# A change to a kernel

A Trainium2 kernel in raw Bass. Each change is traced through the code before it is run; then its result is given, and at the end why.

## The inputs

From the reference program:

~~~python
D_MODEL = 2048
BATCH = 1
SEQ = 256
DEPTH = 2
N_MIXERS = 4
RMS_EPS = 1e-6
ROPE_BASE = 10000.0
QBLOCK = 128
CHUNK = 128
POS_OFFSET_MAX = 1024
MLA_HEADS = 16
MLA_Q_RANK = 512
MLA_KV_RANK = 512
MLA_NOPE = 128
MLA_ROPE = 64
MLA_V = 128
SB_HEADS = 16
SB_HEAD_DIM = D_MODEL // SB_HEADS
SSD_D_INNER = 2 * D_MODEL
SSD_HEAD_DIM = 64
SSD_HEADS = SSD_D_INNER // SSD_HEAD_DIM
SSD_GROUPS = 8
SSD_STATE = 128
SSD_CONV = 4
SSD_CONV_CH = SSD_D_INNER + 2 * SSD_GROUPS * SSD_STATE
SSD_IN_DIM = SSD_D_INNER + SSD_CONV_CH + SSD_HEADS
RET_HEADS = 8
RET_QK_DIM = D_MODEL // RET_HEADS
RET_V_DIM = 2 * D_MODEL // RET_HEADS
RET_IN_DIM = 2 * RET_HEADS * RET_QK_DIM + 2 * RET_HEADS * RET_V_DIM
FFN_HIDDEN = 5632
FFN_CONV = 3
kernel_name = "hybrid_interleaved_mla_sb_ssd_ret"
~~~

The reference program's inputs, by name, type and shape:

~~~text
x: float32 [1, 256, 2048]
positions: int32 [1, 256]
norm_mix: float32 [2, 2048]
norm_ffn: float32 [2, 2048]
norm_final: float32 [2048]
mla_wq_a: float32 [1, 2048, 512]
mla_q_norm: float32 [1, 512]
mla_wq_b: float32 [1, 512, 3072]
mla_wkv_a: float32 [1, 2048, 576]
mla_kv_norm: float32 [1, 512]
mla_wkv_b: float32 [1, 512, 4096]
mla_wo: float32 [1, 2048, 2048]
sb_wqkv: float32 [1, 2048, 6144]
sb_wo: float32 [1, 2048, 2048]
ssd_w_in: float32 [0, 2048, 10304]
ssd_conv_w: float32 [0, 4, 6144]
ssd_conv_b: float32 [0, 6144]
ssd_dt_bias: float32 [0, 64]
ssd_a_log: float32 [0, 64]
ssd_d: float32 [0, 64]
ssd_norm: float32 [0, 4096]
ssd_w_out: float32 [0, 4096, 2048]
ret_w_in: float32 [0, 2048, 12288]
ret_wo: float32 [0, 4096, 2048]
ffn_w_up: float32 [2, 2048, 11264]
ffn_conv_w: float32 [2, 3, 11264]
ffn_conv_b: float32 [2, 11264]
ffn_w_down: float32 [2, 5632, 2048]
~~~

## The kernel

This version passes the check below. Parts that the changes do not touch are left out, as marked.

~~~python
from contextlib import ExitStack
import numpy as np
import concourse.bass as bass
from concourse import mybir
F32 = mybir.dt.float32
F32R = mybir.dt.float32r
I32 = mybir.dt.int32
ALU = mybir.AluOpType
ACT = mybir.ActivationFunctionType
AX_X = mybir.AxisListType.X
P = 128
D = 2048
T = 256
KT = D // P
HEADS = 16
RANK = 512
RT = RANK // P
NOPE, ROPE, VD = 128, 64, 128
QD = NOPE + ROPE
HIDDEN = 5632
FT = HIDDEN // P
UP_PAIRS = FT // 2
EPS = 1e-6
MLA_SCALE = float(QD) ** -0.5
# ... lines 25 to 29 left out
PAIRS = KT // 2
U_QA = 0
U_KVA = U_QA + 4
U_KPE = U_KVA + 4
U_HEADS = U_KPE + 1
# ... lines 35 to 44 left out
G_HEADS = 5
# ... lines 46 to 53 left out
N_MIX0, N_Q, N_KV, N_FFN0, N_MIX1, N_FFN1, N_FINAL = range(7)
SQUARES = (8, 10, 12, 20, 28, 36, 44)
V_NORMS = 8
C_MIX = (0, 16)
C_FFN = (32, 48)
C_FINAL, C_Q, C_KV = 64, 80, 84
VROWS = 88
# ... lines 61 to 65 left out
class Tally:
    def __init__(self):
        self.base, self.n = 0, 0
    def up(self):
        self.n += 1
        return 1
    @property
    def now(self):
        return self.base + self.n
    def enter(self, i, per):
        self.before, self.per = self.base + self.n, per
# ... lines 77 to 80 left out
def first(s, k):
    return isinstance(s, int) and s == k
PLAIN, QUERY, ROTARY_KEY = range(3)
# ... lines 84 to 94 left out
def unit_kind(n):
    return ROTARY_KEY if n == U_KPE else QUERY if U_HEADS <= n < U_WO0 and (n - U_HEADS) % 2 == 0 else PLAIN
def bcast(ap, n):
    return ap.unsqueeze(1).broadcast_to([ap.shape[0], n, ap.shape[1]])
def build(nc, t, out):
    ctx = ExitStack()
    with ctx:
        def sem(name):
            return ctx.enter_context(nc.semaphore(name))
        def sb(name, shape, dt=F32, where=ctx):
            return where.enter_context(nc.sbuf_tensor(name, shape, dt))
# ... lines 106 to 110 left out
        lin = sb("lin", [P, 2, 2, T])
        cv = sb("cv", [P, 2, 2, T])
        acc = sb("acc", [P, 2, T])
        sq = sb("sq", [P, 2, T])
        rstd = sb("rstd", [P, T])
        var = sb("var", [P, T])
        tmp = sb("tmp", [P, T])
# ... lines 118 to 124 stand in the diff
        xtok = sb("xtok", [P, 2, D], F32, early)
        vrows = sb("vrows", [VROWS, 9, P], F32, early)
        early.close()
        o_mla = sb("o_mla", [P, HEADS, 2 * T], F32R, mla)
        qx = sb("qx", [P, RT, 2 * T], F32R, mla)
        kvx = sb("kvx", [P, RT, 2 * T], F32R, mla)
        lat = sb("lat", [P, 2, RT, T], F32, mla)
        qn = sb("qn", [P, 2, 2, T], F32, mla)
        qpe = sb("qpe", [P, 2, T], F32, mla)
        kv = sb("kv", [P, 2, 2, 2, T], F32, mla)
# ... lines 135 to 137 left out
        kpe = sb("kpe", [P, 2, T], F32, mla)
        turn = sb("turn", [P, P], F32, mla)
        add_mask = sb("add_mask", [P, 3 * P], F32, mla)
        cos = sb("cos", [P, T], F32, mla)
        sin = sb("sin", [P, T], F32, mla)
        ru = sb("ru", [P, T], F32, mla)
        rs = sb("rs", [P, T], F32, mla)
# ... lines 145 to 151 left out
        for layer in range(2):
            part = ExitStack()
# ... lines 154 to 166 left out
                nones = sb("nones", [P, P], F32, st)
                st.close()
        last = ExitStack()
        ytok = sb("ytok", [P, 2, D], F32, last)
# ... lines 171 to 177 stand in the diff
        used = sem("used")
        sub = sem("sub")
        staged = sem("staged")
        bank_free = sem("bank_free")
        lin_used = sem("lin_used")
        x_new = sem("x_new")
        h_hi, h_lo = sem("h_hi"), sem("h_lo")
# ... lines 185 to 192 stand in the diff
        scores, biased, expd, probs = sem("scores"), sem("biased"), sem("expd"), sem("probs")
        probs_t, probs_tc = sem("probs_t"), sem("probs_tc")
        o_ps, o_hi, o_free = sem("o_ps"), sem("o_hi"), sem("o_free")
        z_ps, z_log, z_keep, z_cum = sem("z_ps"), sem("z_log"), sem("z_keep"), sem("z_cum")
        a_exp, a_ready = sem("a_exp"), sem("a_ready")
        scaled, conv0, convd, silud = sem("scaled"), sem("conv0"), sem("convd"), sem("silud")
        act_ready, hid_hi, hid_lo = sem("act_ready"), sem("hid_hi"), sem("hid_lo")
        y_scaled, y_t, y_even, y_odd = sem("y_scaled"), sem("y_t"), sem("y_even"), sem("y_odd")
        dve_step, act_step, pool_step = sem("dve_step"), sem("act_step"), sem("pool_step")
# ... lines 202 to 211 left out
        def _(sp):
            def load(n, slot, src, k, width, fresh=False):
                if not fresh:
                    sp.wait_ge(split_lo, 2 * n - 2 * RAW_SLOTS + 2)
                sp.dma_start(raw[:, slot, 0:k * width].rearrange("p (k n) -> p k n", k=k), src
                             ).then_inc(landed[slot], 16)
            def load_pair(n, base, w, col, sizes):
                k0 = 0
# ... lines 220 to 242 stand in the diff
            with sp.Fori(0, STEPS // 2) as i:
                for half in range(2):
                    n = U_HEADS + 4 * i + 2 * half
                    s = 2 * i + half
                    load(n, (U_HEADS + 2 * half) % RAW_SLOTS, w_qb[:, :, bass.ds(s * (2 * QD), 2 * QD)], RT, 2 * QD)
                    load(n + 1, (U_HEADS + 2 * half + 1) % RAW_SLOTS,
                         w_kvb[:, :, bass.ds(s * (4 * P), 4 * P)], RT, 4 * P)
            for l in range(2):
                if l == 1:
                    with sp.Fori(0, STEPS // 2) as i:
                        for half in range(2):
                            for part in range(3):
                                j = 6 * half + 2 * part
# ... lines 256 to 271 left out
            for q in range(4):
                sp.wait_ge(y_even, q + 1)
                sp.wait_ge(y_odd, q + 1)
                sp.dma_start(out_v[:, :, q * 512:(q + 1) * 512], ytok[:, :, q * 512:(q + 1) * 512]
                             ).then_inc(y_out, 16)
            sp.wait_ge(y_out, 64)
        @block.gpsimd
        def _(pool):
            step = Tally()
            g = nc.gpsimd
            g.memset(ident[:, :], 0.0).then_inc(pool_step, step.up())
            pool.wait_ge(pool_step, step.now)
# ... lines 284 to 290 stand in the diff
                pool.wait_ge(ready, count)
                g.tensor_tensor(sq[:, :, :], src, src, ALU.mult).then_inc(pool_step, step.up())
                pool.wait_ge(pool_step, step.now)
                g.tensor_tensor(acc[:, :, :], acc[:, :, :], sq[:, :, :], ALU.add).then_inc(squares, 1)
            def after_squares(count):
                pool.wait_ge(squares, count)
            def restart(norm):
                pool.wait_ge(ssq, norm + 1)
                g.memset(acc[:, :, :], 0.0).then_inc(pool_step, step.up())
                pool.wait_ge(pool_step, step.now)
            for r in range(PAIRS):
                if r:
                    after_squares(r)
                square(x[:, 2 * r:2 * r + 2, :], x_new, r + 1)
            g.memset(turn[:, :], 0.0).then_inc(pool_step, step.up())
            for q, (sign, off) in enumerate(((-1.0, -32), (1.0, 0))):
                pool.wait_ge(pool_step, step.now)
                part = turn[:, :].rearrange("p (b x c) -> p b x c", b=2, x=2)[:, :, q, :]
                g.affine_select(out=part, in_=part, compare_op=ALU.not_equal, fill=sign, base=off,
                                pattern=[[-64, 2], [-1, 32]], channel_multiplier=1).then_inc(consts, 1)
            g.memset(add_mask[:, :], 0.0).then_inc(pool_step, step.up())
            pool.wait_ge(pool_step, step.now)
            for b in (0, 2):
                g.affine_select(out=add_mask[:, b * P:(b + 1) * P], in_=add_mask[:, b * P:(b + 1) * P],
                                compare_op=ALU.is_ge, fill=MASKED, base=0, pattern=[[-1, P]],
                                channel_multiplier=1).then_inc(consts, 1)
            for m, norm in ((0, N_MIX0), (1, N_Q)):
                restart(norm)
# ... lines 319 to 325 stand in the diff
                    g.memset(ntri[:, :], -1.0).then_inc(pool_step, step.up())
                    g.memset(strict[:, :], 1.0).then_inc(pool_step, step.up())
                    g.memset(nones[:, :], -1.0).then_inc(sb_consts, 1)
                    pool.wait_ge(pool_step, step.now)
# ... lines 330 to 335 left out
                    for head in range(HEADS):
                        pool.wait_ge(a_exp, head + 1)
                        part = sa[:, head % 2, :].rearrange("p (b c) -> p b c", b=3)[:, 0:3:2, :]
                        g.affine_select(out=part, in_=part, compare_op=ALU.is_gt, fill=0.0, base=0,
# ... lines 340 to 346 left out
        def _(pe):
# ... lines 348 to 351 left out
            def half_unit(n, parity, pair, src, k0, half, ready=None, whole=False):
                pe.wait_ge(split_lo, 2 * n + (2 if whole else half + 1))
                for k in range(4 * half, 4 * half + 4):
                    if ready is not None and (k0 + k) % 2 == 0:
                        pe.wait_ge(ready[0], ready[1] + (k0 + k) // 2)
                    for m in range(2):
                        c = k * 2 * P + m * P
                        ins = tile(2 * pair + m, src, k0 + k, w_hi[:, parity, c:c + P],
                                   w_lo[:, parity, c:c + P], k0 + k == 0)
                ins.then_inc(used, 2 if whole else 1)
            def unit(n, parity, pair, src, k0, nk, ready=None):
                for half in range(nk // 4):
                    half_unit(n, parity, pair, src, k0, half, ready, whole=nk == 4)
            def free(g, fresh=False):
                if not fresh:
                    pe.wait_ge(bank_free, g)
            def sum_squares(norm):
                pe.wait_ge(squares, SQUARES[norm])
                if norm in (N_Q, N_KV):
# ... lines 371 to 402 stand in the diff
            for k in range(KT):
                if k == KT // 2:
                    pe.wait_ge(split_lo, 2 * n + 2)
# ... lines 406 to 419 stand in the diff
                                                  kv[:, par, j, 1, tt * P:(tt + 1) * P], ident[:, :])
                ins.then_inc(v_t, 1)
                pe.wait_ge(pe_ready, a + 2)
                for j in range(2):
                    for tt in range(2):
                        keys = (tt + 1) * P
                        c = tt * P
                        mm(ps[:, 4 + j, c:c + keys], qn[:, par, j, c:c + P], kv[:, par, j, 0, 0:keys],
                           start=True, stop=False)
                        ins = mm(ps[:, 4 + j, c:c + keys], qpe[:, par, c:c + P], kpe[:, j, 0:keys],
                                 start=False, stop=True)
                    ins.then_inc(scores, 1)
            def mla_turn(a, j):
                pe.wait_ge(probs, 2 * a + j + 1)
                for b in range(3):
                    ins = nc.tensor.transpose(ps[:, 4 + j, b * P:(b + 1) * P], sc[:, j, b * P:(b + 1) * P],
                                              ident[:, :])
                ins.then_inc(probs_t, 1)
            def attend(a, w, values, ready, per):
                pe.wait_ge(v_tok, a + 1)
                pe.wait_ge(o_free, a + 1)
                for j in range(2):
# ... lines 442 to 444 left out
                    ins = mm(ps[:, 7, j * T + P:(j + 1) * T], values[:, 2 * j + 1, :], w[:, j, T:3 * P],
                             start=False, stop=True, skip_group_check=True)
                ins.then_inc(o_ps, 1)
            def mla_step(s, half, before):
                n, g = U_HEADS + 2 * s, G_HEADS + 4 * s
                pq, pk = (U_HEADS + 2 * half) % 2, (U_HEADS + 2 * half + 1) % 2
                b0 = (G_HEADS % 2) * 2
                if first(s, 0):
                    pe.wait_ge(lat_lo, 1)
                free(g)
                pe.wait_ge(split_lo, 2 * n + 1)
                for j in range(2):
                    for k in range(RT):
                        c = (2 * k + j) * P
                        last = tile(b0 + j, qx, k, w_hi[:, pq, c:c + P], w_lo[:, pq, c:c + P], k == 0)
# ... lines 460 to 465 stand in the diff
                    c = slice(HALF + k * P, HALF + (k + 1) * P)
                    last = tile(2 - b0, qx, k, w_hi[:, pq, c], w_lo[:, pq, c], k == 0)
                last.then_inc(used, 2)
                if first(s, 0):
                    pe.wait_ge(lat_lo, 2)
                pe.wait_ge(split_lo, 2 * n + 4)
                for j in range(2):
                    free(g + 2 + j)
                    for m in range(2):
                        for k in range(RT):
                            c = k * 4 * P + (2 * j + m) * P
                            last = tile((b0, 2 - b0)[j] + m, kvx, k, w_hi[:, pk, c:c + P],
# ... lines 478 to 483 left out
                    else:
                        last.then_inc(used, 2)
# ... lines 486 to 518 left out
                    attend(a, pt, vtok, (probs_tc, 2 * a + 1), 1)
            def up_step(l, i, head):
                for j in range(2):
                    free(G_UP[l] + 2 * i + j)
                    for half in range(2):
# ... lines 524 to 530 stand in the diff
                with pe.Fori(1, UP_PAIRS) as i:
                    up_step(l, i, False)
            def down(l):
                with pe.Fori(0, PAIRS // 2) as i:
                    for j in range(2):
# ... lines 536 to 541 left out
            def sb_scores(s, par):
                pe.wait_ge(lin_used, 3 * s + 3)
                for j in range(2):
                    for tt in range(2):
                        ins = nc.tensor.transpose(ps[:, 6, (2 * j + tt) * P:(2 * j + tt + 1) * P],
                                                  sq_v[:, par, j, tt * P:(tt + 1) * P], ident[:, :])
                ins.then_inc(v_t, 1)
# ... lines 549 to 561 left out
                       skip_group_check=True).then_inc(z_cum, 1)
            def sb_step(s, half, before, head=False):
                for part in range(3):
                    free(G_SB + 3 * s + part)
                    for u in range(2):
# ... lines 567 to 573 stand in the diff
                            sb_scores(s - 1, 1 - half)
                        if before and part == 1 and u == 0:
                            sb_cumulate(s - 1)
                        if before and part == 1 and u == 1:
                            attend(STEPS + s - 1, sa, svtok, (a_ready, 2 * (s - 1) + 1), 1)
# ... lines 579 to 586 left out
            def sb():
                sb_step(0, 0, False, head=True)
                with pe.Fori(0, STEPS // 2 - 1) as i:
                    sb_step(2 * i + 1, 1, True)
                    sb_step(2 * i + 2, 0, True)
                sb_step(STEPS - 1, 1, True)
# ... lines 593 to 600 left out
            for r in range(PAIRS):
                pe.wait_ge(y_scaled, r + 1)
                for tt in range(2):
                    for k in range(2):
                        ins = nc.tensor.transpose(ps[:, r, (2 * tt + k) * P:(2 * tt + k + 1) * P],
# ... lines 606 to 608 left out
        def _(act):
            step = Tally()
            f = nc.scalar.activation
            def split(n, base, kind=PLAIN):
                for half in range(2):
                    if half == 0:
                        act.wait_ge(landed[base % RAW_SLOTS], landed_count(n, base))
                    if not (isinstance(n, int) and n < SPLIT_SLOTS):
                        act.wait_ge(used, 2 * n + half - 3)
                    came, goes = parts(kind, half)
                    f(goes(w_hi[:, base % 2, :]), came(raw[:, base % RAW_SLOTS, :]), ACT.Copy).then_inc(split_hi, 1)
            def stage(pair, sem_, count):
                act.wait_ge(sem_, count)
                f(lin[:, pair, :, :], ps[:, 2 * pair:2 * pair + 2, 0:T], ACT.Copy).then_inc(staged, 1)
            def sqrt(norm):
                act.wait_ge(var_done, norm + 1)
                f(tmp[:, :], var[:, :], ACT.Sqrt).then_inc(std_done, 1)
            def scale_h(m, count, col):
                act.wait_ge(x_new, count)
                f(h[:, bass.ds(m, 1), 0:T], x[:, bass.ds(m, 1), :], ACT.Identity,
# ... lines 629 to 661 stand in the diff
                b0 = G_HEADS % 2
                split(n + 1, bn + 1)
                act.wait_ge(sub, 2 * s + 1)
# ... lines 665 to 670 stand in the diff
                split(n + 2, bn + 2, PLAIN if first(s, STEPS - 1) else QUERY)
                for j in range(2):
                    if j == 0:
                        act.wait_ge(sub, 2 * s + 2)
                    else:
                        act.wait_ge(used, 2 * n + 4)
                    bank = 2 * (b0, 1 - b0)[j]
                    f(kv[:, half, j, :, :], ps[:, bank:bank + 2, 0:T], ACT.Copy).then_inc(staged, 1)
# ... lines 679 to 682 left out
            def exponentials(a):
                act.wait_ge(v_t, a + 1)
                f(vtok[:, :, :], ps[:, 6, :].rearrange("p (a d) -> p a d", a=4), ACT.Copy).then_inc(v_tok, 1)
                for j in range(2):
                    act.wait_ge(biased, 2 * a + j + 1)
                    for tt in range(2):
                        c = slice(tt * P, P + 2 * tt * P)
                        ins = f(sc[:, j, c], sc[:, j, c], ACT.Exp, bias=nbias[:, j, tt:tt + 1], scale=MLA_SCALE,
# ... lines 691 to 730 left out
            def conv(l, i, which, pair, count):
                act.wait_ge(scaled, count)
                for m in range(2):
                    col = 2 * i + m + which * FT
                    ins = f(cv[:, which, m:m + 1, :], lin[:, pair, m:m + 1, :], ACT.Identity,
                            scale=vec[:, 4 * l + 2, bass.ds(col, 1)], bias=vec[:, 4 * l + 3, bass.ds(col, 1)])
# ... lines 737 to 760 left out
            def up(l):
                up_step(l, 0, False)
                nc.scalar.preload_act_table(ACT.Silu)
                with act.Fori(1, UP_PAIRS) as i:
                    up_step(l, i, True)
# ... lines 766 to 835 left out
            def sb():
                sb_step(0, 0, False, head=True)
                nc.scalar.preload_act_table_set("natural_log_exp_and_others")
                with act.Fori(0, STEPS // 2 - 1) as i:
                    step.enter(i, 8)
                    sb_step(2 * i + 1, 1, True)
                    sb_step(2 * i + 2, 0, True)
                step.leave(STEPS // 2 - 1)
                sb_step(STEPS - 1, 1, True)
# ... lines 845 to 852 left out
            for r in range(1, PAIRS, 2):
                act.wait_ge(y_t, r + 1)
                f(ytok[:, :, r * 2 * P:(r + 1) * 2 * P], ps[:, r, :].rearrange("p (t c) -> p t c", t=2), ACT.Copy
                  ).then_inc(y_odd, 1)
        @block.vector
        def _(dve):
# ... lines 859 to 861 left out
            def split(n, base, kind=PLAIN):
                for half in range(2):
                    dve.wait_ge(split_hi, 2 * n + half + 1)
                    came, goes = parts(kind, half)
                    tt(goes(w_lo[:, base % 2, :]), came(raw[:, base % RAW_SLOTS, :]),
                       goes(w_hi[:, base % 2, :]).bitcast(F32), ALU.subtract).then_inc(split_lo, 1)
            def gather(g, dst, pair):
# ... lines 869 to 877 stand in the diff
                tt(tmp[:, :], rstd[:, :], rstd[:, :], ALU.mult).then_inc(dve_step, step.up())
                dve.wait_ge(dve_step, step.now)
                tt(tmp[:, :], tmp[:, :], var[:, :], ALU.mult).then_inc(dve_step, step.up())
                dve.wait_ge(dve_step, step.now)
                v.tensor_scalar(tmp[:, :], tmp[:, :], -0.5, 1.5, ALU.mult, ALU.add).then_inc(dve_step, step.up())
# ... lines 883 to 888 stand in the diff
                    ins = v.scalar_tensor_tensor(
                        out=h[:, bass.ds(m + j, 1), T:2 * T], in0=x[:, bass.ds(m + j, 1), :],
# ... lines 891 to 911 stand in the diff
            v.tensor_scalar(ru[:, :], ru[:, :], invf[:, 0:1], None, ALU.mult).then_inc(dve_step, step.up())
            dve.wait_ge(dve_step, step.now)
            v.tensor_scalar(rs[:, :], ru[:, :], 1.0 / (2.0 * np.pi), MAGIC, ALU.mult, ALU.add
                            ).then_inc(dve_step, step.up())
            dve.wait_ge(dve_step, step.now)
            v.tensor_scalar(rs[:, :], rs[:, :], MAGIC, None, ALU.subtract).then_inc(dve_step, step.up())
            for c in (TWO_PI_1, TWO_PI_2, TWO_PI_3):
                dve.wait_ge(dve_step, step.now)
                v.scalar_tensor_tensor(out=ru[:, :], in0=rs[:, :], scalar=-c, in1=ru[:, :], op0=ALU.mult,
                                       op1=ALU.add).then_inc(dve_step, step.up())
            dve.wait_ge(dve_step, step.now)
            v.tensor_scalar(ru[:, :], ru[:, :], -PI_BELOW, PI_BELOW, ALU.max, ALU.min).then_inc(dve_step, step.up())
            dve.wait_ge(dve_step, step.now)
            v.scalar_tensor_tensor(out=rs[:, :], in0=ru[:, :], scalar=-1.0, in1=ru[:, :], op0=ALU.mult,
# ... lines 926 to 963 stand in the diff
                tt(rs[:, :], ps[:, 6, 0:T], sin[:, :], ALU.mult).then_inc(dve_step, step.up())
                dve.wait_ge(dve_step, step.now)
                if done:
                    tt(dst, ru[:, :], rs[:, :], ALU.add).then_inc(pe_ready, 1)
# ... lines 968 to 977 stand in the diff
                    tt(sc[:, j, :], ps[:, 4 + j, 0:3 * P], add_mask[:, :], ALU.add).then_inc(dve_step, step.up())
                    dve.wait_ge(dve_step, step.now)
                    for q in range(2):
                        v.tensor_reduce(nmax[:, j, q:q + 1], sc[:, j, q * P:P + 2 * q * P], AX_X, ALU.max
                                        ).then_inc(dve_step, step.up())
                    dve.wait_ge(dve_step, step.now)
                    v.tensor_scalar(nbias[:, j, :], nmax[:, j, :], -MLA_SCALE, None, ALU.mult).then_inc(biased, 1)
            def normalise(a):
                for j in range(2):
                    dve.wait_ge(expd, 2 * a + j + 1)
                    v.reciprocal(pinv[:, j, :], psum_row[:, j, :]).then_inc(dve_step, step.up())
                    dve.wait_ge(dve_step, step.now)
                    v.tensor_scalar(sc[:, j, 0:P], sc[:, j, 0:P], pinv[:, j, 0:1], None, ALU.mult)
                    v.tensor_scalar(sc[:, j, P:3 * P], sc[:, j, P:3 * P], pinv[:, j, 1:2], None, ALU.mult
                                    ).then_inc(probs, 1)
            def mla_step(s, half, before):
                n, g = U_HEADS + 2 * s, G_HEADS + 4 * s
                bn, b0 = U_HEADS + 2 * half, G_HEADS % 2
                split(n + 1, bn + 1)
# ... lines 997 to 1010 stand in the diff
                dve.wait_ge(o_hi, a + 1)
                tt(o[:, bass.ds(2 * s, 2), T:2 * T], ps[:, 7, :].rearrange("p (a t) -> p a t", a=2),
                   o[:, bass.ds(2 * s, 2), 0:T].bitcast(F32), ALU.subtract).then_inc(o_free, 1)
            mla_step(0, 0, False)
# ... lines 1015 to 1026 left out
            def residual(g, pair, m):
                gather(g, lin[:, pair], pair)
                tt(x[:, bass.ds(m, 2), :], x[:, bass.ds(m, 2), :], lin[:, pair], ALU.add).then_inc(x_new, 1)
# ... lines 1030 to 1048 left out
            def conv(l, i, which, pair):
                q = 2 * (UP_PAIRS * l + i) + which
                dve.wait_ge(conv0, q + 1)
                for tap, lag in ((1, 1), (0, 2)):
                    for m in range(2):
                        col = 2 * i + m + which * FT
                        ins = v.scalar_tensor_tensor(
# ... lines 1056 to 1087 left out
            def up(l):
                up_step(l, 0, False)
                with dve.Fori(0, UP_PAIRS - 1) as i:
                    step.enter(i, 4)
                    up_step(l, i + 1, True)
                step.leave(UP_PAIRS - 1)
# ... lines 1094 to 1118 left out
            def sb_step(s, half, before, head=False):
                n, b = U_SB + 6 * s, U_SB + 6 * half
                g, bg = G_SB + 3 * s, G_SB + 3 * half
                def part_out(part):
                    pair = (bg + part) % 2
                    gather(g + part, lin[:, pair], pair)
                    if part == 0:
                        for j in range(2):
                            ins = v.scalar_tensor_tensor(out=sq_q[:, half, j, :], in0=lin[:, pair, j, :],
# ... lines 1128 to 1155 left out
            def sb():
                sb_step(0, 0, False, head=True)
                with dve.Fori(0, STEPS // 2 - 1) as i:
                    step.enter(i, 4)
                    sb_step(2 * i + 1, 1, True)
                    sb_step(2 * i + 2, 0, True)
                step.leave(STEPS // 2 - 1)
                sb_step(STEPS - 1, 1, True)
# ... lines 1164 to 1172 left out
            for r in range(PAIRS):
                for k in range(2 * r, 2 * r + 2):
                    ins = v.scalar_tensor_tensor(out=yf[:, k, :], in0=x[:, k, :],
# ... lines 1176 to 1191 left out
    half = ROPE // 2
# ... lines 1193 to 1203 left out
~~~

## The check

Each version is built for the chip and then run in the instruction-level simulator with its race detector on. The run must end, and the outputs must be finite and agree with the reference within bounds. A version can fail by a data race, a semaphore race, a deadlock, NaN or inf, wrong values, a read of memory that it has not written, or a refusal by the build. The simulator fills memory that was never written with NaN and refuses most reads of bytes that still belong to an earlier tile.

## Change 1, to the kernel above

~~~diff
--- before.py
+++ after.py
@@ -118,7 +118,6 @@
         vec = sb("vec", [P, 9, VROWS])
         ident = sb("ident", [P, P])
         ones = sb("ones", [P, P])
-        eps = sb("eps", [P, 1])
         ps = ctx.enter_context(nc.psum_tensor("ps", [P, 8, 512], F32))
         mla = ExitStack()
         early = ExitStack()
@@ -171,7 +170,9 @@
         yf = sb("yf", [P, KT, T], F32, last)
         last.close()
         landed = [sem(f"landed{i}") for i in range(RAW_SLOTS)]
-        x_in, vec_in, pos_in, y_out = sem("x_in"), sem("vec_in"), sem("pos_in"), sem("y_out")
+        x_in = [sem("x_in_first"), sem("x_in_second")]
+        norms_in, conv_in = sem("norms_in"), sem("conv_in")
+        pos_in, y_out = sem("pos_in"), sem("y_out")
         consts = sem("consts")
         sb_consts = sem("sb_consts")
         split_hi, split_lo = sem("split_hi"), sem("split_lo")
@@ -185,8 +186,9 @@
         squares = sem("squares")
         ssq = sem("ssq")
         var_done, std_done, rstd_done = sem("var_done"), sem("std_done"), sem("rstd_done")
-        xt_done = sem("xt_done")
-        lat_ready, lat_hi, lat_lo, lat_w = sem("lat_ready"), sem("lat_hi"), sem("lat_lo"), sem("lat_w")
+        xt_done, vec_t = sem("xt_done"), sem("vec_t")
+        lat_hi, lat_lo, lat_w = sem("lat_hi"), sem("lat_lo"), sem("lat_w")
+        kv_scaled = sem("kv_scaled")
         rope_arg, rope_tab = sem("rope_arg"), sem("rope_tab")
         pe_lin, pe_swap, pe_ready = sem("pe_lin"), sem("pe_swap"), sem("pe_ready")
         v_t, v_tok = sem("v_t"), sem("v_tok")
@@ -220,23 +222,31 @@
                 for j, k in enumerate(sizes):
                     load(n + j, (base + j) % RAW_SLOTS, w[:, k0:k0 + k, bass.ds(col, 2 * P)], k, 2 * P)
                     k0 += k
-            sp.dma_start(xtok[:, :, :], t["x"][0].rearrange("(t p) d -> p t d", p=P)).then_inc(x_in, 16)
-            for l in range(2):
-                sp.dma_start(vrows[:, 4 * l:4 * l + 3, :],
-                             t["ffn_conv_w"][l].rearrange("t (m p) -> m t p", p=P)).then_inc(vec_in, 16)
-                sp.dma_start(vrows[:, 4 * l + 3, :],
-                             t["ffn_conv_b"][l].rearrange("(m p) -> m p", p=P)).then_inc(vec_in, 16)
-            for name, c, n in (("norm_mix", C_MIX[0], 32), ("norm_ffn", C_FFN[0], 32),
-                               ("mla_q_norm", C_Q, 4), ("mla_kv_norm", C_KV, 4)):
-                sp.dma_start(vrows[c:c + n, V_NORMS, :], t[name].rearrange("l (m p) -> (l m) p", p=P)
-                             ).then_inc(vec_in, 16)
-            sp.dma_start(vrows[C_FINAL:C_FINAL + 16, V_NORMS, :],
-                         t["norm_final"].rearrange("(m p) -> m p", p=P)).then_inc(vec_in, 16)
-            for j in range(4):
+            def load_x(half):
+                c = slice(half * D // 2, (half + 1) * D // 2)
+                sp.dma_start(xtok[:, :, c], t["x"][0].rearrange("(t p) d -> p t d", p=P)[:, :, c]).then_inc(x_in[half], 16)
+            def load_qa(j):
                 load(U_QA + j, j, w_qa[:, 8 * (j % 2):8 * (j % 2) + 8, 2 * P * (j // 2):2 * P * (j // 2 + 1)],
                      8, 2 * P, fresh=True)
             sp.dma_start(tmp[:, :].bitcast(I32), t["positions"].broadcast_to([P, T])).then_inc(pos_in, 16)
             sp.dma_start(invf[:, :], t["inv_freq"]).then_inc(pos_in, 16)
+            load_x(0)
+            for name, c, n in (("norm_mix", C_MIX[0], 32), ("norm_ffn", C_FFN[0], 32),
+                               ("mla_q_norm", C_Q, 4), ("mla_kv_norm", C_KV, 4)):
+                sp.dma_start(vrows[c:c + n, V_NORMS, :], t[name].rearrange("l (m p) -> (l m) p", p=P)
+                             ).then_inc(norms_in, 16)
+            sp.dma_start(vrows[C_FINAL:C_FINAL + 16, V_NORMS, :],
+                         t["norm_final"].rearrange("(m p) -> m p", p=P)).then_inc(norms_in, 16)
+            load_qa(0)
+            load_x(1)
+            load_qa(1)
+            load_qa(2)
+            for l in range(2):
+                sp.dma_start(vrows[:, 4 * l:4 * l + 3, :],
+                             t["ffn_conv_w"][l].rearrange("t (m p) -> m t p", p=P)).then_inc(conv_in, 16)
+                sp.dma_start(vrows[:, 4 * l + 3, :],
+                             t["ffn_conv_b"][l].rearrange("(m p) -> m p", p=P)).then_inc(conv_in, 16)
+            load_qa(3)
             for j in range(2):
                 load_pair(U_KVA + 2 * j, U_KVA + 2 * j, w_kva, 2 * P * j, (8, 8))
             load(U_KPE, U_KPE % RAW_SLOTS, w_kva[:, :, RANK:RANK + ROPE], KT, ROPE)
@@ -284,7 +294,6 @@
             g.affine_select(out=ident[:, :], in_=ident[:, :], compare_op=ALU.not_equal, fill=1.0, base=0,
                             pattern=[[-1, P]], channel_multiplier=1).then_inc(consts, 1)
             g.memset(ones[:, :], 1.0).then_inc(consts, 1)
-            g.memset(eps[:, :], EPS).then_inc(consts, 1)
             g.memset(acc[:, :, :], 0.0).then_inc(pool_step, step.up())
             pool.wait_ge(pool_step, step.now)
             def square(src, ready, count):
@@ -319,7 +328,7 @@
                 for j in range(2):
                     if j:
                         after_squares(SQUARES[norm] + 1)
-                    square(lat[:, m, 2 * j:2 * j + 2, :], lat_ready, 2 * m + j + 1)
+                    square(lat[:, m, 2 * j:2 * j + 2, :], bank_free, 2 * m + j + 2)
             for phase, norm in ((1, N_KV), (2, N_FFN0), (3, N_MIX1), (4, N_FFN1)):
                 restart(norm)
                 if phase == 3:
@@ -371,32 +380,41 @@
                     pe.wait_ge(var_done, norm)
                 mm(ps[:, 7, 0:T], ones[:, :], acc[:, 0, :], start=True, stop=False)
                 mm(ps[:, 7, 0:T], ones[:, :], acc[:, 1, :], start=False, stop=True).then_inc(ssq, 1)
-            pe.wait_ge(consts, 3)
-            pe.wait_ge(vec_in, 9 * 16)
-            for b in range(9):
-                ins = nc.tensor.transpose(ps[:, b // 5, (b % 5) * VROWS:(b % 5 + 1) * VROWS], vrows[:, b, :],
-                                          ident[0:VROWS, 0:VROWS])
-            ins.then_inc(xt_done, 1)
-            pe.wait_ge(x_in, 16)
-            for r in range(PAIRS):
-                if r < 2:
-                    pe.wait_ge(bank_free, 1)
+            def turn_x(r):
                 for k in range(2):
                     for tt in range(2):
                         ins = nc.tensor.transpose(ps[:, r, (2 * k + tt) * P:(2 * k + tt + 1) * P],
                                                   xtok[:, tt, (2 * r + k) * P:(2 * r + k + 1) * P], ident[:, :])
                 ins.then_inc(xt_done, 1)
+            pe.wait_ge(consts, 2)
+            pe.wait_ge(x_in[0], 16)
+            for r in range(PAIRS // 2):
+                turn_x(r)
+            pe.wait_ge(norms_in, 5 * 16)
+            nc.tensor.transpose(ps[:, 7, 0:VROWS], vrows[:, V_NORMS, :], ident[0:VROWS, 0:VROWS]).then_inc(vec_t, 1)
+            pe.wait_ge(x_in[1], 16)
+            for r in range(PAIRS // 2, PAIRS):
+                if r == 7:
+                    pe.wait_ge(bank_free, 1)
+                turn_x(r)
             pe.wait_ge(x_new, 4)
             for g in range(4):
                 free(g, fresh=g < 2)
                 for j in range(2):
                     n = 2 * g + j
                     unit(n, n % 2, g % 2, h, 8 * j, 8, ready=(h_lo, 1) if g == 0 else None)
-                    if n == 0:
+                    if n == 1:
+                        pe.wait_ge(conv_in, 4 * 16)
+                        pe.wait_ge(x_new, 6)
+                        for b in range(8):
+                            ins = nc.tensor.transpose(ps[:, 4 + b // 4, (b % 4) * VROWS:(b % 4 + 1) * VROWS],
+                                                      vrows[:, b, :], ident[0:VROWS, 0:VROWS])
+                        ins.then_inc(vec_t, 1)
+                    if n == 2:
                         pe.wait_ge(x_new, 8)
                         sum_squares(N_MIX0)
-                if g == 2:
-                    sum_squares(N_Q)
+                    if n == 4:
+                        sum_squares(N_Q)
             g, n = 4, U_KPE
             free(g)
             pe.wait_ge(split_lo, 2 * n + 1)
@@ -406,14 +424,11 @@
                 c = slice(k * P, (k + 1) * P)
                 last = tile(2 * (g % 2), h, k, w_hi[:, n % 2, c], w_lo[:, n % 2, c], k == 0)
             last.then_inc(used, 2)
-            sum_squares(N_KV)
             def swap(ready, count):
                 pe.wait_ge(ready, count)
                 mm(ps[:, 6, 0:T], turn[:, :], ru[:, :], start=True, stop=True).then_inc(pe_swap, 1)
-            pe.wait_ge(consts, 7)
-            swap(pe_lin, 1)
             def mla_scores(a, par):
-                pe.wait_ge(bank_free, 4 * a + G_HEADS + 5)
+                pe.wait_ge(kv_scaled, 2 * a + 2)
                 for j in range(2):
                     for tt in range(2):
                         ins = nc.tensor.transpose(ps[:, 6, (2 * j + tt) * P:(2 * j + tt + 1) * P],
@@ -460,6 +475,10 @@
                 last.then_inc(sub, 1)
                 if before:
                     mla_scores(s - 1, 1 - half)
+                if first(s, 0):
+                    pe.wait_ge(consts, 6)
+                    swap(pe_lin, 1)
+                    sum_squares(N_KV)
                 free(g + 1)
                 pe.wait_ge(split_lo, 2 * n + 2)
                 for k in range(RT):
@@ -524,7 +543,7 @@
                         b = U_UP[l] + 2 * j + half
                         unit(U_UP[l] + 4 * i + 2 * j + half, b % 2, (G_UP[l] + j) % 2, h, 8 * half, 8,
                              ready=(h_lo, 8 * (2 * l + 1) + 1) if head and j == 0 else None)
-                        if head and j == 0 and half == 1:
+                        if head and j == 0 and half == 0:
                             sum_squares((N_FFN0, N_FFN1)[l])
             def up(l):
                 up_step(l, 0, True)
@@ -567,7 +586,7 @@
                         b = U_SB + 6 * half + 2 * part + u
                         unit(U_SB + 6 * s + 2 * part + u, b % 2, (G_SB + 3 * half + part) % 2, h, 8 * u, 8,
                              ready=(h_lo, 17) if head and part == 0 else None)
-                        if head and part == 0 and u == 1:
+                        if head and part == 0 and u == 0:
                             sum_squares(N_MIX1)
                             pe.wait_ge(sb_consts, 4)
                         if before and part == 0 and u == 0:
@@ -629,33 +648,40 @@
                   scale=vec[:, V_NORMS, bass.ds(col + m, 1)])
                 f(h[:, bass.ds(m + 1, 1), 0:T], x[:, bass.ds(m + 1, 1), :], ACT.Identity,
                   scale=vec[:, V_NORMS, bass.ds(col + m + 1, 1)]).then_inc(h_hi, 1)
+            def latent_hi(m, col, dst):
+                for k in range(RT):
+                    ins = f(dst[:, k, 0:T], lat[:, m, k, :], ACT.Identity, scale=vec[:, V_NORMS, col + k:col + k + 1])
+                ins.then_inc(lat_hi, 1)
+            act.wait_ge(rope_arg, 1)
+            f(sin[:, :], ru[:, :], ACT.Sin)
+            f(cos[:, :], rs[:, :], ACT.Sin).then_inc(rope_tab, 1)
+            act.wait_ge(bank_free, 1)
+            for r in range(4):
+                scale_h(2 * r, r + 1, C_MIX[0])
             split(0, 0)
-            for r in range(PAIRS):
+            for r in range(4, 6):
                 scale_h(2 * r, r + 1, C_MIX[0])
-            act.wait_ge(rope_arg, 1)
-            f(sin[:, :], ru[:, :], ACT.Sin).then_inc(act_step, step.up())
-            f(cos[:, :], rs[:, :], ACT.Sin).then_inc(rope_tab, 1)
             split(1, 1)
-            for n in range(U_HEADS):
-                if n >= 1:
-                    split(n + 1, n + 1, unit_kind(n + 1))
-                if n == 1:
+            for r in range(6, 8):
+                scale_h(2 * r, r + 1, C_MIX[0])
+            for n in range(1, U_HEADS):
+                split(n + 1, n + 1, unit_kind(n + 1))
+                if n == 4:
                     sqrt(N_MIX0)
-                g = (n - 1) // 2
-                if n % 2:
-                    if g >= 2:
-                        act.wait_ge(lat_ready, g - 1)
-                    stage(g % 2, used, 2 * n + 2)
                 if n == 5:
                     sqrt(N_Q)
+                if n == 6:
                     act.wait_ge(lat_w, 1)
                     f(qx[:, :, 0:T], lat[:, 0], ACT.Copy).then_inc(lat_hi, 1)
-            act.wait_ge(lat_ready, 3)
+                if n % 2:
+                    g = n // 2
+                    act.wait_ge(used, 2 * n + 2)
+                    f(lat[:, g // 2, 2 * (g % 2):2 * (g % 2) + 2, :], ps[:, 2 * (g % 2):2 * (g % 2) + 2, 0:T],
+                      ACT.Copy).then_inc(staged, 1)
+            act.wait_ge(bank_free, 5)
+            latent_hi(1, C_KV, kvx)
             act.wait_ge(used, 2 * U_KPE + 2)
             f(lin[:, 0, 0, :], ps[:, 0, 0:T], ACT.Copy).then_inc(staged, 1)
-            sqrt(N_KV)
-            act.wait_ge(lat_w, 2)
-            f(kvx[:, :, 0:T], lat[:, 1], ACT.Copy).then_inc(lat_hi, 1)
             def mla_step(s, half, before):
                 n, g = U_HEADS + 2 * s, G_HEADS + 4 * s
                 bn = U_HEADS + 2 * half
@@ -665,6 +691,8 @@
                 f(qn[:, half, :, :], ps[:, 2 * b0:2 * b0 + 2, 0:T], ACT.Copy).then_inc(staged, 1)
                 if before:
                     exponentials(s - 1)
+                if first(s, 0):
+                    sqrt(N_KV)
                 act.wait_ge(used, 2 * n + 2)
                 act.wait_ge(pe_ready, s + 1)
                 f(rs[:, :], ps[:, 2 * (1 - b0), 0:T], ACT.Copy).then_inc(staged, 1)
@@ -869,9 +897,14 @@
                 dve.wait_ge(staged, g + 1)
                 tt(dst, dst, ps[:, 2 * pair:2 * pair + 2, T:2 * T], ALU.add).then_inc(bank_free, 1)
                 dve.wait_ge(bank_free, g + 2)
-            def rms(norm, width):
+            def variance(norm, width):
                 dve.wait_ge(ssq, norm + 1)
                 v.tensor_scalar(var[:, :], ps[:, 7, 0:T], 1.0 / width, EPS, ALU.mult, ALU.add).then_inc(var_done, 1)
+            def latent_variance(norm):
+                dve.wait_ge(ssq, norm + 1)
+                v.scalar_tensor_tensor(out=var[:, :], in0=ps[:, 7, 0:T], scalar=1.0 / RANK, in1=eps_var[:, :],
+                                       op0=ALU.mult, op1=ALU.add).then_inc(var_done, 1)
+            def inverse_root(norm):
                 dve.wait_ge(std_done, norm + 1)
                 v.reciprocal(rstd[:, :], tmp[:, :]).then_inc(dve_step, step.up())
                 dve.wait_ge(dve_step, step.now)
@@ -883,6 +916,9 @@
                 dve.wait_ge(dve_step, step.now)
                 tt(rstd[:, :], rstd[:, :], tmp[:, :], ALU.mult).then_inc(rstd_done, 1)
                 dve.wait_ge(rstd_done, norm + 1)
+            def rms(norm, width):
+                variance(norm, width)
+                inverse_root(norm)
             def low_h(m, count, col):
                 dve.wait_ge(h_hi, count)
                 for j in range(2):
@@ -891,21 +927,8 @@
                         scalar=vec[:, V_NORMS, bass.ds(col + m + j, 1)],
                         in1=h[:, bass.ds(m + j, 1), 0:T].bitcast(F32), op0=ALU.mult, op1=ALU.subtract)
                 ins.then_inc(h_lo, 1)
-            dve.wait_ge(xt_done, 1)
-            v.tensor_copy(vec[:, 0:5, :], ps[:, 0, 0:5 * VROWS].rearrange("p (b m) -> p b m", b=5)
-                          ).then_inc(dve_step, step.up())
-            v.tensor_copy(vec[:, 5:9, :], ps[:, 1, 0:4 * VROWS].rearrange("p (b m) -> p b m", b=4)
-                          ).then_inc(bank_free, 1)
-            dve.wait_ge(bank_free, 1)
-            for r in range(PAIRS):
-                dve.wait_ge(xt_done, r + 2)
-                v.tensor_copy(x[:, 2 * r:2 * r + 2, :], ps[:, r, :].rearrange("p (k t) -> p k t", k=2)
-                              ).then_inc(x_new, 1)
-            dve.wait_ge(x_new, PAIRS)
-            for r in range(PAIRS):
-                low_h(2 * r, r + 1, C_MIX[0])
-                if r == 0:
-                    split(0, 0)
+            rstd_x, eps_var = cv[:, 0, 0, :], cv[:, 0, 1, :]
+            v.memset(kpe[:, :, :], 0.0).then_inc(dve_step, step.up())
             dve.wait_ge(pos_in, 32)
             v.tensor_copy(ru[:, :], tmp[:, :].bitcast(I32)).then_inc(dve_step, step.up())
             dve.wait_ge(dve_step, step.now)
@@ -926,38 +949,71 @@
                                    op1=ALU.min).then_inc(dve_step, step.up())
             dve.wait_ge(dve_step, step.now)
             v.tensor_scalar(rs[:, :], rs[:, :], float(np.pi / 2), None, ALU.add).then_inc(rope_arg, 1)
+            def x_out(r):
+                dve.wait_ge(xt_done, r + 1)
+                v.tensor_copy(x[:, 2 * r:2 * r + 2, :], ps[:, r, :].rearrange("p (k t) -> p k t", k=2)
+                              ).then_inc(x_new, 1)
+            for r in range(4):
+                x_out(r)
+            dve.wait_ge(vec_t, 1)
+            v.tensor_copy(vec[:, V_NORMS, :], ps[:, 7, 0:VROWS]).then_inc(bank_free, 1)
+            dve.wait_ge(bank_free, 1)
+            dve.wait_ge(x_new, 4)
+            for r in range(4):
+                low_h(2 * r, r + 1, C_MIX[0])
+            split(0, 0)
+            for r in range(4, 8):
+                x_out(r)
+            dve.wait_ge(x_new, PAIRS)
+            for r in range(4, 6):
+                low_h(2 * r, r + 1, C_MIX[0])
+            split(1, 1)
+            for r in range(6, 8):
+                low_h(2 * r, r + 1, C_MIX[0])
             dve.wait_ge(rope_tab, 1)
-            v.memset(kpe[:, :, :], 0.0).then_inc(dve_step, step.up())
-            dve.wait_ge(dve_step, step.now)
-            split(1, 1)
-            rms(N_MIX0, D)
-            def latent_norm(m, norm, col, dst):
-                rms(norm, RANK)
-                for k in range(RT):
-                    ins = v.scalar_tensor_tensor(out=lat[:, m, k, :], in0=lat[:, m, k, :],
-                                                 scalar=vec[:, V_NORMS, col + k:col + k + 1], in1=rstd[:, :],
-                                                 op0=ALU.mult, op1=ALU.mult)
-                ins.then_inc(lat_w, 1)
-                dve.wait_ge(lat_hi, m + 1)
-                tt(dst[:, :, T:2 * T], lat[:, m], dst[:, :, 0:T].bitcast(F32), ALU.subtract).then_inc(lat_lo, 1)
-            v.tensor_copy(cv[:, 0, 0, :], rstd[:, :]).then_inc(dve_step, step.up())
-            dve.wait_ge(dve_step, step.now)
             for n in range(1, U_HEADS):
                 split(n + 1, n + 1, unit_kind(n + 1))
+                if n == 2:
+                    dve.wait_ge(vec_t, 2)
+                    for b in range(2):
+                        v.tensor_copy(vec[:, 4 * b:4 * b + 4, :],
+                                      ps[:, 4 + b, 0:4 * VROWS].rearrange("p (b m) -> p b m", b=4)
+                                      ).then_inc(dve_step, step.up())
+                    dve.wait_ge(dve_step, step.now)
+                if n == 3:
+                    variance(N_MIX0, D)
+                    dve.wait_ge(var_done, 1)
+                    v.tensor_scalar(eps_var, var[:, :], EPS, None, ALU.mult).then_inc(dve_step, step.up())
+                if n == 4:
+                    inverse_root(N_MIX0)
+                    v.tensor_copy(rstd_x, rstd[:, :]).then_inc(dve_step, step.up())
+                    dve.wait_ge(dve_step, step.now)
+                if n == 5:
+                    latent_variance(N_Q)
+                    inverse_root(N_Q)
+                if n == 6:
+                    for k in range(RT):
+                        ins = v.scalar_tensor_tensor(out=lat[:, 0, k, :], in0=lat[:, 0, k, :],
+                                                     scalar=vec[:, V_NORMS, C_Q + k:C_Q + k + 1], in1=rstd[:, :],
+                                                     op0=ALU.mult, op1=ALU.mult)
+                    ins.then_inc(lat_w, 1)
+                if n == 7:
+                    dve.wait_ge(lat_hi, 1)
+                    tt(qx[:, :, T:2 * T], lat[:, 0], qx[:, :, 0:T].bitcast(F32), ALU.subtract).then_inc(lat_lo, 1)
                 if n % 2:
                     g = n // 2
-                    gather(g, lin[:, g % 2], g % 2)
-                    tt(lat[:, g // 2, 2 * (g % 2):2 * (g % 2) + 2, :], lin[:, g % 2], bcast(cv[:, 0, 0, :], 2),
-                       ALU.mult).then_inc(lat_ready, 1)
-                    dve.wait_ge(lat_ready, g + 1)
-                if n == 5:
-                    latent_norm(0, N_Q, C_Q, qx)
+                    gather(g, lat[:, g // 2, 2 * (g % 2):2 * (g % 2) + 2, :], g % 2)
+            dve.wait_ge(lat_hi, 2)
+            for k in range(RT):
+                ins = v.scalar_tensor_tensor(out=kvx[:, k, T:2 * T], in0=lat[:, 1, k, :],
+                                             scalar=vec[:, V_NORMS, C_KV + k:C_KV + k + 1],
+                                             in1=kvx[:, k, 0:T].bitcast(F32), op0=ALU.mult, op1=ALU.subtract)
+            ins.then_inc(lat_lo, 1)
             dve.wait_ge(staged, 5)
             tt(lin[:, 0, 0, :], lin[:, 0, 0, :], ps[:, 0, T:2 * T], ALU.add).then_inc(bank_free, 1)
             dve.wait_ge(bank_free, 6)
-            tt(ru[:, :], lin[:, 0, 0, :], cv[:, 0, 0, :], ALU.mult).then_inc(pe_lin, 1)
+            tt(ru[:, :], lin[:, 0, 0, :], rstd_x, ALU.mult).then_inc(pe_lin, 1)
             dve.wait_ge(pe_lin, 1)
-            latent_norm(1, N_KV, C_KV, kvx)
             def rotate(dst, count, done):
                 dve.wait_ge(pe_swap, count)
                 tt(ru[:, :], ru[:, :], cos[:, :], ALU.mult).then_inc(dve_step, step.up())
@@ -968,10 +1024,14 @@
                 else:
                     tt(dst, ru[:, :], rs[:, :], ALU.add).then_inc(dve_step, step.up())
                     dve.wait_ge(dve_step, step.now)
-            rotate(ru[:, :], 1, False)
-            v.tensor_copy(kpe[0:ROPE, 0, :], ru[0:ROPE, :]).then_inc(o_free, 1)
-            v.tensor_copy(kpe[ROPE:P, 1, :], ru[ROPE:P, :]).then_inc(pe_ready, 1)
-            dve.wait_ge(consts, 7)
+            def rotary_key():
+                rotate(ru[:, :], 1, False)
+                v.tensor_copy(kpe[0:ROPE, 0, :], ru[0:ROPE, :]).then_inc(o_free, 1)
+                v.tensor_copy(kpe[ROPE:P, 1, :], ru[ROPE:P, :]).then_inc(pe_ready, 1)
+                dve.wait_ge(consts, 6)
+            def gather_scaled(g, dst, pair):
+                gather(g, dst, pair)
+                tt(dst, dst, bcast(rstd[:, :], 2), ALU.mult).then_inc(kv_scaled, 1)
             def mask_and_max(a):
                 for j in range(2):
                     dve.wait_ge(scores, 2 * a + j + 1)
@@ -997,14 +1057,18 @@
                 gather(g, qn[:, half], b0)
                 if before:
                     mask_and_max(s - 1)
+                if first(s, 0):
+                    rotary_key()
+                    latent_variance(N_KV)
+                    inverse_root(N_KV)
                 dve.wait_ge(staged, g + 2)
                 tt(ru[:, :], rs[:, :], ps[:, 2 * (1 - b0), T:2 * T], ALU.add).then_inc(bank_free, 1)
                 if before:
                     normalise(s - 1)
                 split(n + 2, bn + 2, PLAIN if first(s, STEPS - 1) else QUERY)
-                gather(g + 2, kv[:, half, 0], b0)
+                gather_scaled(g + 2, kv[:, half, 0], b0)
                 rotate(qpe[:, half, :], s + 2, True)
-                gather(g + 3, kv[:, half, 1], 1 - b0)
+                gather_scaled(g + 3, kv[:, half, 1], 1 - b0)
                 if before:
                     out_lo(s - 1, s - 1, o_mla)
             def out_lo(a, s, o):
~~~

### Trace

1. The hunks in order.
   - Allocation: `eps` goes. Semaphores: `x_in` becomes a pair, `norms_in`/`conv_in` replace `vec_in`, `vec_t` and `kv_scaled` are new, `lat_ready` goes.
   - SP: positions first, `x` in two halves, norm rows, weights, conv rows.
   - Pool: `consts` loses one increment; the latent squares wait on `bank_free`.
   - PE: x transposes without offset, norm rows into bank 7, conv rows into banks 4 and 5, `sum_squares` moved, the key swap moved into step 0, `mla_scores` on `kv_scaled`.
   - PE, FFN and SB heads: `sum_squares` after the first unit.
   - ACT: Sin first, staging straight into `lat`, `latent_hi`, `sqrt(N_KV)` in step 0.
   - DVE: `variance`/`inverse_root`, `rstd_x`/`eps_var` in `cv`, raw latents, key and KV norm in step 0, `gather_scaled`.

2. Loads. `norms_in` gets four loop DMAs plus the final norm, 80, matching `5 * 16`. Their rows are 32+32+16+4+4 = 88 = VROWS, so all of plane 8 is written. `conv_in` gets 2 x 2 DMAs, 64. Each waiter takes the full sum of its own semaphore, so no partial completions can satisfy it. `xtok` half 0 holds columns 0..1023, and `turn_x(3)` reads up to column 8*128 = 1024. That closes.

3. Does the early overlay clash with early MLA writes? `xtok` is 16384 bytes and `vrows` 4608, 20992 together. `o_mla` comes first after `early.close()` and takes 16*512*4 = 32768. Therefore `kpe`, `lat`, `qx`, `sin` and `cos` lie above both early tensors. The `kpe` memset at the start and ACT's early `sin` do not touch them. `o_mla` is written only after PE has passed the conv transposes.

4. Constants. ident and ones give 2; two turn selects and two mask selects give 6. `pe.wait_ge(consts, 2)` and both waits for 6 agree. Pool reaches the mask before `restart(N_MIX0)`, needing only `x_new` up to 8.

5. PSUM at the start. `turn_x(0..3)` fill banks 0..3, then the norm transpose fills bank 7. DVE copies it with `bank_free` 1, and `r == 7` waits for 1 before overwriting. Units 0 and 1 write banks 0 and 1 after `x_new` 4. Conv transposes write banks 4 and 5 after `x_new` 6, so DVE has finished reading them. `sum_squares(N_MIX0)` writes bank 7 after `x_new` 8. No shared-bank overlap remains.

6. Is there a startup cycle? DVE does rope, `x_out(0..3)`, norms, `low_h` 0..3, `split(0)`, `x_out(4..7)`. ACT does Sin, then four `scale_h`, then `split(0)`, which needs only `landed[0]`. It then waits for `x_new` 5, which DVE supplies after its split. PE unit 0 needs `h_lo` to 4; unit 1 needs `split(1)` and `h_lo` to 8. DVE's `low_h(8..)` follows ACT's `scale_h` for r = 4, 5, then both do `split(1)`. No cycle.

7. Loop n = 1..8. At n = 1 `gather(0)` gives `bank_free` 2. At n = 2 DVE waits `vec_t` 2, issued by PE after unit 1. At n = 3 it waits ssq 1, issued after unit 2, then `gather(1)` gives 3. PE after unit 4 waits squares 10: Pool needs `bank_free` 2 and 3, exactly gathers 0 and 1. Pool's KV pair waits for 4 and 5, gathers 2 and 3. PE's `free(4)` wants 4, meaning gather 2 released banks 0 and 1. ACT's split(9) wants `used` 16, reached by unit 7. ACT then waits `bank_free` 5, from DVE at n = 7. All are reachable.

8. Buffers in the loop. ACT writes the slice of `lat` for g, and DVE adds in place after `staged` g+1. `lat[:, 0]` is rescaled at n = 6; Pool's reads finished before squares 10, hence before ssq 2, which DVE waited for at n = 5. `lat_w` precedes ACT's copy and `lat_hi` 1 precedes DVE's subtraction. `eps_var` is written at n = 3; `inverse_root` at n = 4 waits a later `dve_step` before the read at n = 5. `var` is overwritten only after `std_done` 1 and DVE's own waited reads. `tmp` is rewritten by `sqrt(N_Q)` only after `var_done` 2, which DVE issues after finishing `rstd`.

9. Algebra. With v = mean(x²)+EPS and rstd_x² = 1/v, normalising `raw*rstd_x` equals `raw / sqrt(mean(raw²) + EPS*v)`, which is `latent_variance`. Q multiplies by `rstd`. KV leaves it out of `kvx` and applies it per token after projection, where the free axis is tokens, so it commutes. The key uses `rstd_x`, as required. The result is the same up to rounding.

10. Step 0. PE needs `bank_free` 5, `lat_lo` 1 and `split_lo` 19, then `swap(pe_lin, 1)`. DVE raised `pe_lin` before the step. DVE gathers `qn` and waits `pe_swap` 1. PE then sends ssq 3, requiring squares 12 and `var_done` 2, both available. ACT's `sqrt(N_KV)` waits `var_done` 3, DVE's next work, with no need of ACT beyond the staged `qn`. ACT writes `rs` after `pe_ready` 1, so after the key's rotation. `latent_variance(N_KV)` is a legal PSUM plus SBUF read; only one tensor input is PSUM.

11. `o_free` 1 now rises before DVE reads bank 7 for N_KV. Could `attend(0)` overwrite it? `attend` also waits `v_tok` 1, which depends on PE's transposes behind `kv_scaled` 2. That comes after `inverse_root(N_KV)`. Ordered.

12. `mla_scores(a)` waits `2 * a + 2`: each step has two scaled gathers. Both K and V are then final. The query rotate comes before the second on DVE, so its bank 6 read precedes the transposes. For a = 7 the count is 16 = 2*8.

13. Moved FFN and SB sums. They need all residuals. Unit half 1 already needed `h_lo` to the eighth pair of chunks, hence all `x_new`. Any DVE work before the last residual thus could not depend on half 1. At SB, `sb_consts` is sent by Pool after ssq 5, and PE sends that first. No cycle is shown.

14. Sin has no increment and `rope_tab` rides on Cos. The Trainium skill ("PSUM — Partial Sum Buffer") describes the ScalarE queue as strict FIFO, and the prior `act_step` on Sin was not what DVE waited for. The activation Tally stays consistent, since both the increment and its count are removed. Left-out lines could still name `eps`; none printed does.

15. The riskiest new access is bank 7 around N_KV, closed by `pe.wait_ge(kv_scaled, 2 * a + 2)` before `v_t` and `v_tok`. No printed line leads to a failure, so the forecast is a pass.

Verdict before the run: it passes the check (chance of passing: 84 in 100).

### Result

The version passed the check.

## Why change 1 passed

A near version failed with a semaphore race:

~~~text
SemaphoreRace: PE (I-1093) waits for semaphore $104 x_in >= 16, which can be met by SP (I-54) (incremented it to 16) and also by SP (I-61) (incremented it to 32): on hardware the wait may pass after either.
~~~

From that version to this one:

~~~diff
--- before.py
+++ after.py
@@ -171,5 +171,6 @@
         last.close()
         landed = [sem(f"landed{i}") for i in range(RAW_SLOTS)]
-        x_in, norms_in, conv_in = sem("x_in"), sem("norms_in"), sem("conv_in")
+        x_in = [sem("x_in_first"), sem("x_in_second")]
+        norms_in, conv_in = sem("norms_in"), sem("conv_in")
         pos_in, y_out = sem("pos_in"), sem("y_out")
         consts = sem("consts")
@@ -224,5 +225,5 @@
             def load_x(half):
                 c = slice(half * D // 2, (half + 1) * D // 2)
-                sp.dma_start(xtok[:, :, c], t["x"][0].rearrange("(t p) d -> p t d", p=P)[:, :, c]).then_inc(x_in, 16)
+                sp.dma_start(xtok[:, :, c], t["x"][0].rearrange("(t p) d -> p t d", p=P)[:, :, c]).then_inc(x_in[half], 16)
             def load_qa(j):
                 load(U_QA + j, j, w_qa[:, 8 * (j % 2):8 * (j % 2) + 8, 2 * P * (j // 2):2 * P * (j // 2 + 1)],
@@ -387,10 +388,10 @@
                 ins.then_inc(xt_done, 1)
             pe.wait_ge(consts, 2)
-            pe.wait_ge(x_in, 16)
+            pe.wait_ge(x_in[0], 16)
             for r in range(PAIRS // 2):
                 turn_x(r)
             pe.wait_ge(norms_in, 5 * 16)
             nc.tensor.transpose(ps[:, 7, 0:VROWS], vrows[:, V_NORMS, :], ident[0:VROWS, 0:VROWS]).then_inc(vec_t, 1)
-            pe.wait_ge(x_in, 32)
+            pe.wait_ge(x_in[1], 16)
             for r in range(PAIRS // 2, PAIRS):
                 if r == 7:
~~~

The easiest place to break is the split load of `x`. Two DMAs now fill `xtok`, and PE starts on the first half while the second may still be in flight.

The near version put both DMAs on one semaphore with `.then_inc(x_in, 16)`, and PE waited for 16, then 32. Its message says that the wait `x_in >= 16` "can be met by" I-54 (to 16) "and also by" I-61 (to 32). I-54 and I-61 are `load_x(0)` and `load_x(1)`, the only instructions that increment `x_in`; five norm-row loads and `load_qa(0)` stand between them, which fits the gap of seven.

The passing version differs in three places. It declares `x_in = [sem("x_in_first"), sem("x_in_second")]`, increments with `.then_inc(x_in[half], 16)`, and waits with `pe.wait_ge(x_in[0], 16)` and `pe.wait_ge(x_in[1], 16)`. Each semaphore has one DMA and one full count.

The rule comes from the message. The DMA page of the Trainium skill gives the chip's side: DMAs finish on up to 16 engines independently, and two in flight on one semaphore can fill each other's count. Use one semaphore per in-flight slot.

`norms_in` and `conv_in` stay shared, but their only printed waits take the whole sums, 80 and 64. `x_in[0]` guards columns 0 to 1023, exactly what `turn_x(0)` to `turn_x(3)` read. Chip behaviour: not run.

The trace in hindsight. The forecast was right. Step 2 decided it for the load: "Each waiter takes the full sum of its own semaphore". The near run confirms that this is the fault which separate semaphores prevent. Step 15 instead named bank 7 around N_KV as the riskiest access, and no run shows that place failing.



The pass settles, for the simulator, the bank 7 order of step 11, the startup order of step 6 and the rescaling algebra of step 9. Step 13 rested partly on left-out residual and FFN code, and step 14 on left-out lines for any other use of `eps`. The build and the run passing answer both for this check only.

To carry over. When one DMA is split in two so that a consumer can start on the first part, check that each partial wait has a semaphore that no other in-flight DMA increments; a shared one fits a wait for the full sum, or a partial wait when each increment that it does not count is ordered after the wait or after the increments that it counts.
